# A change to a kernel

A Trainium2 kernel in raw Bass. Each change is traced through the code before it is run; then its result is given, and at the end why.

## The inputs

From the reference program:

~~~python
D_MODEL = 1024
BATCH = 1
SEQ = 256
DEPTH = 2
N_HEADS = 8
HEAD_DIM = D_MODEL // N_HEADS
ROT_DIM = HEAD_DIM // 4
ROPE_THETA = 500000.0
D_FF = ((8 * D_MODEL // 3 + 255) // 256) * 256
MOBA_BLOCK = 256
MOBA_TOPK = 3
MOBA_Q_CHUNK = 64
SB_Q_BLOCK = 128
N_A_LAYERS = DEPTH // 2
N_B_LAYERS = DEPTH - N_A_LAYERS
DEEPNORM_ALPHA = (2.0 * DEPTH) ** 0.25
DEEPNORM_BETA = (8.0 * DEPTH) ** -0.25
LN_EPS = 1e-5
N_SUB = 3
NEG_INF = -1e30
kernel_name = 'yoco_moba_stickbreak_macaron_deepnorm_adaln'
_drawn_inputs = setup_inputs
def setup_inputs(seed: int = 0) -> dict:
    key = jax.random.key(seed)
    ks = jax.random.split(key, 14)
    d, f = D_MODEL, D_FF
    nrm = jax.random.normal
    return {
        'x': nrm(ks[0], (BATCH, SEQ, d), jnp.float32),
        'c': nrm(ks[1], (BATCH, d), jnp.float32),
        'w_ada': nrm(ks[2], (DEPTH, d, 3 * N_SUB * d), jnp.float32) * (0.1 * d ** -0.5),
        'b_ada': nrm(ks[3], (DEPTH, 3 * N_SUB * d), jnp.float32) * 0.01,
        'ln_g': 1.0 + 0.02 * nrm(ks[4], (DEPTH, N_SUB, d), jnp.float32),
        'ln_b': 0.02 * nrm(ks[5], (DEPTH, N_SUB, d), jnp.float32),
        'w_ffn_in': nrm(ks[6], (DEPTH, 2, d, 2 * f), jnp.float32) * d ** -0.5,
        'w_ffn_out': nrm(ks[7], (DEPTH, 2, f, d), jnp.float32) * (f ** -0.5 * DEEPNORM_BETA),
        'w_qkv_a': nrm(ks[8], (N_A_LAYERS, d, 3 * d), jnp.float32) * d ** -0.5,
        'w_q_b': nrm(ks[9], (N_B_LAYERS, d, d), jnp.float32) * d ** -0.5,
        'w_kv_ada': nrm(ks[10], (d, 2 * d), jnp.float32) * (0.1 * d ** -0.5),
        'b_kv_ada': nrm(ks[11], (2 * d,), jnp.float32) * 0.01,
        'w_kv_b': nrm(ks[12], (d, 2 * d), jnp.float32) * d ** -0.5,
        'w_o': nrm(ks[13], (DEPTH, d, d), jnp.float32) * (d ** -0.5 * DEEPNORM_BETA),
    }
def setup_inputs(seed=0):
    import zlib
    import numpy as np
    out = dict(_drawn_inputs(seed))
    spreads = {}
    factors = {'b_ada': 8.0, 'b_kv_ada': 8.0}
    for name, (base, spread) in spreads.items():
        noise = np.random.default_rng([zlib.crc32(name.encode()), seed]).standard_normal(out[name].shape)
        drawn = base * np.exp(spread * noise) if base else spread * noise
        out[name] = __import__('jax').numpy.asarray(drawn.astype(out[name].dtype))
    for name, factor in factors.items():
        out[name] = (out[name] * factor).astype(out[name].dtype)
    return out
~~~

## The kernel

This version passes the check below. Parts that the changes do not touch are left out, as marked.

~~~python
import math
from contextlib import ExitStack
import numpy as np
import concourse.bass as bass
from concourse import mybir
F32 = mybir.dt.float32
F32R = mybir.dt.float32r
BF16 = mybir.dt.bfloat16
ACT = mybir.ActivationFunctionType
ALU = mybir.AluOpType
AX = mybir.AxisListType
P = 128
D = 1024
SEQ = 256
KT = D // P
TT = SEQ // P
HEADS = 8
DH = D // HEADS
ROT = DH // 4
# ... lines 20 to 26 left out
CH = 2048
RAW = 6
STAGED = 8
# ... lines 30 to 47 left out
UNITS = len(ORDER)
# ... lines 49 to 57 left out
        (unit(1, 6), unit(1, 7), 4)]
GATE_OF = [unit(0, 2), unit(0, 5), unit(0, 8), unit(1, 2), unit(1, 5), unit(1, 8)]
# ... lines 60 to 65 stand in the diff
    0, 128, 256, 384, 512, 640, 896, 1152)
C_ALL = 1280
# ... lines 68 to 71 left out
def build(nc, x, c, w_ada, b_ada, ln_g, ln_b, w_ffn_in, w_ffn_out, w_qkv_a, w_q_b,
          w_kv_ada, b_kv_ada, w_kv_b, w_o, consts, out):
    ctx = ExitStack()
    with ctx:
        def sb(name, shape, dt=F32):
            return ctx.enter_context(nc.sbuf_tensor(name, shape, dt))
        def sem(name):
            return ctx.enter_context(nc.semaphore(name))
        raw = sb("raw", [P, RAW, CH])
# ... lines 81 to 85 left out
        x_sb = sb("x_sb", [P, TT, D])
        hT_hi = sb("hT_hi", [P, KT, SEQ], F32R)
        hT_lo = sb("hT_lo", [P, KT, SEQ], F32R)
# ... lines 89 to 94 left out
        b_row = sb("b_row", [P, D])
# ... lines 96 to 99 left out
        modT = sb("modT", [P, UNITS, KT])
# ... lines 101 to 106 left out
        sd = sb("sd", [P, TT])
        rstd = sb("rstd", [P, TT])
# ... lines 109 to 125 left out
        cos_t = cst[0:ROT, C_COS:C_COS + SEQ]
        sin_t = cst[0:ROT, C_SIN:C_SIN + SEQ]
# ... lines 128 to 134 left out
        z = qT[:, :, :].rearrange("p (t h) s -> p t (h s)", t=TT)
        h_fulls = [h_full[:, :, :], tmp[:, 0:1024].rearrange("p (k t) -> p k t", k=KT)]
        psum = ctx.enter_context(nc.psum_tensor("psum", [P, 8, 512], F32))
        gu = [psum[:, 0, :], psum[:, 1, :]]
        misc = [psum[:, 2, :], psum[:, 3, :]]
        misc2 = psum[:, 2:4, :].rearrange("p b n -> p (b n)")
# ... lines 141 to 146 stand in the diff
        w_used = sem("w_used")
        ada_in = [sem(f"ada_in{i}") for i in range(2)]
        staged_in = [sem(f"staged_in{i}") for i in range(2)]
        bias_in = sem("bias_in")
# ... lines 151 to 156 stand in the diff
        c_in = sem("c_in")
        rows_in = sem("rows_in")
# ... lines 159 to 162 left out
        ln_row_in = sem("ln_row_in")
        turned = sem("turned")
        h_act = sem("h_act")
        h_dve = sem("h_dve")
        h_hi_ready = sem("h_hi_ready")
        h_lo_ready = sem("h_lo_ready")
# ... lines 169 to 179 left out
        sd_ready = sem("sd_ready")
        xn_ready = sem("xn_ready")
        x_ready = sem("x_ready")
        out_done = sem("out_done")
# ... lines 184 to 197 left out
        expn_done = sem("expn_done")
        ln1p_done = sem("ln1p_done")
# ... lines 200 to 205 stand in the diff
        def ada_view(w):
            return w.rearrange("(p k) n -> p k n", k=8)
        def columns_chunk(w, start):
            return [rows_by_tile(w)[:, half * 4:half * 4 + 4, bass.ds(start, 256)] for half in range(2)]
        def inner_chunk(w, start):
            return [rows_by_tile(w)[:, :, bass.ds(start + half * DFF, P)] for half in range(2)]
        def rows_chunk(w, start):
            return [rows_by_tile(w[bass.ds(start + half * P, P), :]) for half in range(2)]
        def staged(m):
            if m < RAW:
                return raw[:, m, :].rearrange("p (k n) -> p k n", k=2), raw_in[m]
            return ada[:, m % 2, :, :], staged_in[m % 2]
# ... lines 218 to 221 left out
        def _(sp):
            def load(n, halves, at=None):
                if at is not None or n >= RAW:
                    sp.wait_ge(w_lo_ready, n - RAW + 1 if at is None else at + (n - RAW + 1))
                else:
                    sp.wait_ge(acc_steps, 2 * n + 2)
                for half, src in enumerate(halves):
                    dst = raw[:, n % RAW, half * (CH // 2):(half + 1) * (CH // 2)]
                    sp.dma_start(dst.rearrange("p (k n) -> p k n", n=src.shape[2]), src).then_inc(raw_in[n % RAW], 16)
            def load_step(w_in, w_out, n, s, b=None):
                at, c = (None, 0) if b is None else (6 * b, 512 * b)
# ... lines 233 to 235 left out
            def load_ffn(f):
# ... lines 237 to 242 left out
                if f == 0:
                    sp.dma_start(cst[:, P:], consts[:, P:]).then_inc(cst_in, 16)
                with sp.Fori(0, (STEPS - 1 - peeled) // 2) as b:
# ... lines 246 to 249 left out
                for j in range(4):
                    load(N_WO[layer] + j, rows_chunk(w_o[layer], 256 * j))
# ... lines 252 to 259 stand in the diff
                sp.dma_start(x_sb[:, t, :], x[0, t * P:(t + 1) * P, :]).then_inc(x_in, 16)
            load_ffn(0)
# ... lines 262 to 268 left out
            for n, w, at in PROJ[2]:
                load(n, columns_chunk(w, at))
# ... lines 271 to 279 stand in the diff
                layer, j = ORDER[u]
                w, b = (w_kv_ada, b_kv_ada) if layer == KV else (w_ada[layer], b_ada[layer])
                if u in GATE_OF:
                    g = GATE_OF.index(u)
                    if g:
                        pool.wait_ge(acc_steps, 8 * GATE_OF[g - 1] + 1)
                    else:
                        pool.wait_ge(set_up, 1)
                    pool.dma_start(bias0[0:1, :], b[j * D:(j + 1) * D].rearrange("(a n) -> a n", a=1))\
                        .then_inc(bias_in, 16)
                for q in range(4):
                    pool.wait_ge(acc_steps, 8 * u + 2 * q - 2)
                    pool.dma_start(ada[:, q % 2, :, :],
                                   ada_view(w)[:, 2 * q:2 * q + 2, j * D:(j + 1) * D])\
                        .then_inc(ada_in[q % 2], 16)
            for u in range(STAGED // 4, UNITS):
                load_unit(u)
# ... lines 297 to 303 stand in the diff
            def silu(f, n, s, t, at=0):
                act.wait_ge(w_used, (n + 3 * s - 1 if s else n) + t + 1 + at)
                nc.scalar.activation(silu_t[:, t, :], gu[t][:, 0:SEQ], ACT.Silu).then_inc(silu_ready, 1)
            def inner_hi(f, s, t, turn=0):
                act.wait_ge(a_ready, 2 * STEPS * f + 2 * s + t + 1 + 4 * turn)
                nc.scalar.activation(a_hi[:, s % 2, t, :], a_full[:, t, :], ACT.Copy).then_inc(a_hi_ready, 1)
            def ffn_step(f, n, s, at=0, turn=0):
                for t in range(2):
                    silu(f, n, s, t, at)
                    split_hi(n + 3 * s + 2 + t, at, turn)
                    inner_hi(f, s, t, turn)
                split_hi(n + 3 * s + 4, at, turn)
            def ffn(f):
# ... lines 317 to 319 left out
                with act.Fori(0, LOOPS) as b:
                    for s in (1, 2):
                        ffn_step(f, n, s, at=6 * b, turn=b)
                    if first_unit is not None:
                        keep_unit(b + first_unit)
# ... lines 325 to 328 left out
                split_hi(n + 3 * s + 2)
                inner_hi(f, s, 0)
                silu(f, n, s, 1)
                inner_hi(f, s, 1)
                if f < 3:
# ... lines 334 to 342 stand in the diff
                last.then_inc(mod_ready, 1)
            def load_ln_rows(i):
                if i:
                    act.wait_ge(x_ready, 2 * i)
                act.dma_start(g_row[:, :], ln_g[i // 3, i % 3, :].partition_broadcast(P)).then_inc(ln_row_in, 16)
                act.dma_start(b_row[:, :], ln_b[i // 3, i % 3, :].partition_broadcast(P)).then_inc(ln_row_in, 16)
            def keep_gate(i):
# ... lines 350 to 368 stand in the diff
                nc.scalar.activation(y_tok[t], z[:, t, :], ACT.Square, bias=nmean[:, t:t + 1],
                                     accum_out=sq[:, t:t + 1]).then_inc(sq_ready, 1)
                act.wait_ge(sq_ready, 2 * i + t + 1)
                nc.scalar.activation(sd[:, t:t + 1], sq[:, t:t + 1], ACT.Sqrt, scale=1.0 / D, bias=eps_t[:, 0:1])\
                  .then_inc(sd_ready, 1)
            def norm(i, h, last_chunk):
                deviation(i, 0)
# ... lines 376 to 383 stand in the diff
                nc.scalar.activation(hT_hi[:, h, :], gu[h % 2][:, 0:SEQ], ACT.Copy).then_inc(yT_hi_ready, 1)
            nc.scalar.preload_act_table(ACT.Silu)
# ... lines 386 to 392 left out
            act.wait_ge(c_in, 16)
# ... lines 394 to 406 stand in the diff
            n = N_QKV
            for i in range(8):
                split_hi(n + i + 2)
# ... lines 410 to 412 left out
                if i == 0:
                    act.wait_ge(x_ready, 2)
                nc.scalar.activation((qT, kT)[i // 4][:, 2 * (i % 4):2 * (i % 4) + 2, :],
                                     gu[i % 2].rearrange("p (h t) -> p h t", h=2), ACT.Copy).then_inc(proj_kept, 1)
            nc.scalar.preload_act_table(ACT.Exp)
            def keep_v(i):
                act.wait_ge(w_used, n + 8 + i + 1)
                nc.scalar.activation(v_sb[:, :, 256 * i:256 * i + 256],
                                     gu[i % 2].rearrange("p (t n) -> p t n", t=2), ACT.Copy).then_inc(proj_kept, 1)
            def soft_exp(h):
                act.wait_ge(nmax_ready, h + 1)
                if h >= 2:
                    act.wait_ge(probT_ready, h - 1)
                nc.scalar.activation(prob[:, h % 2, 0:P], y[h % 2][:, 0:P], ACT.Exp, scale=SCALE,
                                     bias=nmx[:, h, 0:1], accum_out=rs[:, h, 0:1])
                nc.scalar.activation(prob[:, h % 2, P:384], y[h % 2][:, P:384], ACT.Exp, scale=SCALE,
                                     bias=nmx[:, h, 1:2], accum_out=rs[:, h, 1:2]).then_inc(exp_done, 1)
            def keep_probT(h):
                act.wait_ge(probT_ready, h + 1)
                nc.scalar.activation(qT[:, h, :], y[2 + h % 2][:, 0:SEQ], ACT.Copy)
# ... lines 433 to 440 stand in the diff
            for h in range(4):
                keep_yT(0, h)
            keep_gate(1)
            split_hi(N_WO[0] + 2)
            keep_yT(0, 4)
            keep_yT(0, 5)
            split_hi(N_WO[0] + 3)
# ... lines 448 to 450 left out
            split_hi(N_WO[0] + 4)
# ... lines 452 to 454 left out
            norm(2, 3, LAST_CHUNK[2])
# ... lines 456 to 464 stand in the diff
                    h_hi(4, 1)
                act.wait_ge(w_used, n + i + 1)
                if i < 4:
                    nc.scalar.activation(kT[:, 2 * i:2 * i + 2, :], gu[i % 2].rearrange("p (h t) -> p h t", h=2),
                                         ACT.Copy).then_inc(proj_kept, 1)
                else:
                    nc.scalar.activation(v_sb[:, :, 256 * (i - 4):256 * (i - 4) + 256],
                                         gu[i % 2].rearrange("p (t n) -> p t n", t=2), ACT.Copy)\
# ... lines 473 to 478 left out
            def stick_logs(h):
                act.wait_ge(z_ready, h + 1)
                if h >= 4:
                    act.wait_ge(pv_ready, HEADS + h - 3)
# ... lines 483 to 490 left out
            for i in range(4):
# ... lines 492 to 496 left out
                if i == 0:
                    act.wait_ge(x_ready, 2 * 3 + 2)
                nc.scalar.activation(qT[:, 2 * i:2 * i + 2, :], gu[i % 2].rearrange("p (h t) -> p h t", h=2),
                                     ACT.Copy, scale=SCALE).then_inc(proj_kept, 1)
# ... lines 501 to 511 left out
            for j in range(1, 3):
                split_hi(N_WO[1] + j + 2)
# ... lines 514 to 520 left out
        def _(dve):
            steps = [0]
            def own(instruction):
                steps[0] += 1
                instruction.then_inc(dve_step, 1)
                dve.wait_ge(dve_step, steps[0])
            def split_lo(n, at=0):
                dve.wait_ge(w_hi_ready, n + at + 1)
                nc.vector.tensor_tensor(w_lo[:, n % SPL, :], raw[:, n % RAW, :], w_hi[:, n % SPL, :].bitcast(F32),
                                        ALU.subtract).then_inc(w_lo_ready, 1)
            def accumulate(u, q, gate_i=None):
# ... lines 532 to 538 stand in the diff
                    src = ada[:, q % 2, :, :]
                    dve.wait_ge(ada_in[q % 2], 32 * u + (16 * (q // 2) + 16 - 8 * STAGED))
# ... lines 541 to 546 stand in the diff
                            nc.vector.tensor_scalar(sums, src[:, r, :], factor, None, ALU.mult).then_inc(acc_steps, 1)
                            continue
                        dve.wait_ge(bias_in, 16 * gate_i + 16)
                        base = bias0[:, :]
                    else:
                        dve.wait_ge(acc_steps, 8 * u + 2 * q + r)
                        base = sums
                    nc.vector.scalar_tensor_tensor(out=sums, in0=src[:, r, :], scalar=factor, in1=base,
                                                   op0=ALU.mult, op1=ALU.add).then_inc(acc_steps, 1)
            def coefficients(i):
                shift, scale, norm_i = H_OF[i]
                dve.wait_ge(mod_ready, kept(scale))
                a, b = coef[:, i, 0, :], coef[:, i, 1, :]
                both = modT[:, shift:scale + 1, :]
                own(nc.vector.tensor_tensor(both, both, biasT[:, BIAS_AT[shift]:BIAS_AT[scale] + 1, :], ALU.add))
                if norm_i is None:
                    nc.vector.tensor_copy(b, modT[:, shift, :])
                    nc.vector.tensor_scalar_add(a, modT[:, scale, :], 1.0).then_inc(coef_ready, 1)
# ... lines 565 to 570 left out
                nc.vector.scalar_tensor_tensor(out=a, in0=modT[:, scale, :], scalar=1.0, in1=g_t,
                                               op0=ALU.add, op1=ALU.mult).then_inc(coef_ready, 1)
            def inner(f, s, t, turn=0):
                dve.wait_ge(silu_ready, 2 * STEPS * f + 2 * s + t + 1 + 4 * turn)
                nc.vector.tensor_tensor(a_full[:, t, :], gu[t][:, SEQ:2 * SEQ], silu_t[:, t, :], ALU.mult)\
                  .then_inc(a_ready, 1)
            def inner_lo(f, s, t, turn=0):
                dve.wait_ge(a_hi_ready, 2 * STEPS * f + 2 * s + t + 1 + 4 * turn)
                nc.vector.tensor_tensor(a_lo[:, s % 2, t, :], a_full[:, t, :], a_hi[:, s % 2, t, :].bitcast(F32),
                                        ALU.subtract).then_inc(a_lo_ready, 1)
# ... lines 581 to 590 left out
            def ffn(f, operands):
                n, i, first_unit = N_FFN[f], NORM_OF_FFN[f], FIRST_UNIT[f]
                ffn_step(f, n, 0)
                with dve.Fori(0, LOOPS) as b:
                    if first_unit is None:
                        for s in (1, 2):
                            ffn_step(f, n, s, at=6 * b, turn=b)
                    else:
                        u = b + first_unit
                        ffn_step(f, n, 1, at=6 * b, turn=b, u=u, parts=((0,), (1,), ()))
                        ffn_step(f, n, 2, at=6 * b, turn=b, u=u, parts=((2,), (3,), ()))
                ffn_step(f, n, STEPS - 2, u=GATE_OF[i], parts=((0, 1), (2,), (3,)), gate_i=i)
# ... lines 603 to 607 left out
                    coefficients(h)
                inner(f, s, 1)
# ... lines 610 to 629 stand in the diff
                own(nc.vector.scalar_tensor_tensor(out=z[:, t, cols], in0=x_sb[:, t, cols], scalar=ALPHA,
                                                   in1=z[:, t, cols], op0=ALU.mult, op1=ALU.add,
                                                   accum_out=total[:, part:part + 1]))
            def residual_first(i):
                dve.wait_ge(gate_ready, i + 1)
                dve.wait_ge(y_ready, 2 * i + 1)
                residual(0, 0, D, 0)
                nc.vector.tensor_scalar(nmean[:, 0:1], total[:, 0:1], -1.0 / D, None, ALU.mult).then_inc(mean_ready, 1)
                dve.wait_ge(y_ready, 2 * i + 2)
                residual(1, 0, D // 2, 1)
            def residual_second(i):
                dve.wait_ge(w_used, LAST_CHUNK[i] + 1)
                residual(1, D // 2, D // 2, 2)
                nc.vector.tensor_scalar(nmean[:, 1:2], total[:, 1:2], total[:, 2:3], -1.0 / D, ALU.add, ALU.mult)\
                  .then_inc(mean_ready, 1)
            def normalise(i, t):
                dve.wait_ge(sd_ready, 2 * i + t + 1)
                own(nc.vector.reciprocal(rstd[:, t:t + 1], sd[:, t:t + 1]))
                for half in range(2):
                    part = z[:, t, half * (D // 2):(half + 1) * (D // 2)]
                    nc.vector.tensor_scalar(part, part, nmean[:, t:t + 1], rstd[:, t:t + 1],
                                            ALU.add, ALU.mult).then_inc(xn_ready, 1)
            def new_x(i, t):
                dve.wait_ge(ln_row_in, 32 * (i + 1))
                dve.wait_ge(xn_ready, 4 * i + 2 * t + 2)
                own(nc.vector.tensor_tensor(x_sb[:, t, :], z[:, t, :], g_row[:, :], ALU.mult))
                nc.vector.tensor_tensor(x_sb[:, t, :], x_sb[:, t, :], b_row[:, :], ALU.add).then_inc(x_ready, 1)
            def norm(i, h, last_chunk):
                residual_first(i)
                normalise(i, 0)
                residual_second(i)
# ... lines 661 to 688 stand in the diff
            nc.vector.memset(bias0[:, :], 0.0).then_inc(set_up, 1)
            dve.wait_ge(cond_ready, 1)
# ... lines 691 to 703 stand in the diff
            n = N_QKV
            def rope(i):
                side = (qT, kT)[i // 4][0:ROT, 2 * (i % 4):2 * (i % 4) + 2, :]
                two = [ROT, 2, SEQ]
# ... lines 708 to 710 left out
                own(nc.vector.tensor_tensor(rope_t.rearrange("p (h t) -> p h t", h=2),
                                            misc[i % 2][0:ROT, :].rearrange("p (h t) -> p h t", h=2),
                                            sin_t.unsqueeze(1).to_broadcast(two), ALU.mult))
                own(nc.vector.tensor_tensor(side, side, cos_t.unsqueeze(1).to_broadcast(two), ALU.mult))
                nc.vector.tensor_tensor(side, side, rope_t.rearrange("p (h t) -> p h t", h=2), ALU.add)\
                  .then_inc(rope_done, 1)
            for i in range(8):
# ... lines 718 to 720 left out
                if i == 0:
                    dve.wait_ge(cst_in, 32)
                    for m, mask in enumerate((ident, causal, strict)):
                        last = nc.vector.tensor_copy(masks[:, m, :], mask)
                    last.then_inc(masks_ready, 1)
                if 2 <= i < 6:
                    accumulate(GATE_OF[1], i - 2, 1)
            def soft_max(h):
                dve.wait_ge(score_ready, h + 1)
                nc.vector.reduce_max(mx[:, h, 0:1], y[h % 2][:, 0:P], AX.X)
                own(nc.vector.reduce_max(mx[:, h, 1:2], y[h % 2][:, P:384], AX.X))
                nc.vector.tensor_scalar(nmx[:, h, :], mx[:, h, :], -SCALE, None, ALU.mult).then_inc(nmax_ready, 1)
            def soft_scale(h):
                dve.wait_ge(exp_done, h + 1)
                own(nc.vector.reciprocal(rinv[:, h, :], rs[:, h, :]))
                nc.vector.tensor_scalar(prob[:, h % 2, 0:P], prob[:, h % 2, 0:P], rinv[:, h, 0:1], None, ALU.mult)
                nc.vector.tensor_scalar(prob[:, h % 2, P:384], prob[:, h % 2, P:384], rinv[:, h, 1:2], None,
                                        ALU.mult).then_inc(prob_ready, 1)
            for i in range(4):
                soft_max(2 * i)
                soft_max(2 * i + 1)
# ... lines 742 to 749 stand in the diff
            split_lo(N_WO[0] + 2)
            keep_yT(0, 4)
# ... lines 752 to 758 left out
            norm(2, 3, LAST_CHUNK[2])
            for i in range(8):
# ... lines 761 to 774 stand in the diff
                if h >= 2:
                    dve.wait_ge(stick_ready, h - 1)
                own(nc.vector.scalar_tensor_tensor(out=sp_t[:, h % 2, :], in0=y[h % 4][:, 0:384], scalar=0.0,
                                                   in1=stick[:, h % 4, :], op0=ALU.max, op1=ALU.add))
                nc.vector.tensor_tensor(sp_t[:, h % 2, 0:P], sp_t[:, h % 2, 0:P], keep, ALU.mult)
                nc.vector.tensor_tensor(sp_t[:, h % 2, SEQ:384], sp_t[:, h % 2, SEQ:384], keep, ALU.mult)\
                  .then_inc(keepsum_ready, 1)
# ... lines 782 to 789 stand in the diff
                    split_lo(N_WO[1] + 2)
            for j in range(1, 3):
# ... lines 792 to 796 left out
        def _(pe):
            def three(dst, stat, mov, start, stop):
                (s_hi, s_lo), (m_hi, m_lo) = stat, mov
                nc.tensor.matmul(dst, s_hi, m_hi, start=start, stop=False)
                nc.tensor.matmul(dst, s_hi, m_lo, start=False, stop=False)
                return nc.tensor.matmul(dst, s_lo, m_hi, start=False, stop=stop)
# ... lines 803 to 808 left out
            def w_rows(n, j, half):
                at = j * 1024 + half * 512
                return w_hi[:, n % SPL, at:at + 512], w_lo[:, n % SPL, at:at + 512]
            def h_all(k):
# ... lines 813 to 823 stand in the diff
            def turn_unit(u, sums=acc):
                pe.wait_ge(acc_steps, 8 * u + 8)
                for k in range(KT):
                    last = nc.tensor.transpose(misc[k // 4][:, (k % 4) * P:(k % 4 + 1) * P],
                                               sums[:, k * P:(k + 1) * P], ident)
                last.then_inc(unit_out, 1)
            def spread_gate(i):
                pe.wait_ge(acc_steps, 8 * GATE_OF[i] + 8)
                for half in range(2):
                    last = nc.tensor.matmul(misc[half], neg_ones[:, :], acc[:, half * 512:(half + 1) * 512],
                                            start=True, stop=True)
                last.then_inc(unit_out, 1)
            def columns_out(n, dst, inner=False, at=0, h=None):
# ... lines 837 to 844 stand in the diff
            def tokens_out(n, dst, signal_first=False):
                pe.wait_ge(w_lo_ready, n + 1)
                for t in range(TT):
                    for k in range(KT):
                        last = three(dst[:, t * 256:(t + 1) * 256], h_tok(k, t), w_wide(n, k),
                                     k == 0, k == KT - 1)
                    if t == 0 and signal_first:
                        last.then_inc(kv_tile_done, 1)
                last.then_inc(w_used, 1)
            def clear(bank):
                nc.tensor.matmul(bank, zeros[:, 0:P], zeros[:, :], start=True, stop=False)
            def stay_busy(times):
                for _ in range(times):
                    nc.tensor.matmul(gu[0], zeros[:, 0:P], zeros[:, :], start=True, stop=True)
            def first_pair(n, h, src, ready, inner=False):
                if src is not None:
                    for t in range(TT):
                        turn_tile(src, t, ready(t))
                        stay_busy(WAIT_PRODUCTS[t])
# ... lines 864 to 867 left out
            def add_rows(n, operand, t, first=False, last=False, halves=(0, 1)):
                for j in range(2):
                    hi, lo = operand(j, t)
                    for half in halves:
                        m = w_rows(n, j, half)
                        dst = y[2 * t + half]
# ... lines 874 to 890 left out
            def in_tile(f, n, s, t, at=0, turn=0):
                pe.wait_ge(a_ready, 2 * STEPS * f + 2 * s + t - 1 + 4 * turn)
# ... lines 893 to 897 left out
            def ffn_out(f, n, s, at=0, turn=0):
                pe.wait_ge(*inner_done(f, s, turn))
# ... lines 900 to 902 left out
            def ffn(f, src, ready):
# ... lines 904 to 919 left out
                pe.wait_ge(mod_ready, kept(GATE_OF[NORM_OF_FFN[f]]))
# ... lines 921 to 925 left out
            def weigh_values(layer, h, first, second):
                if layer == 0:
                    pe.wait_ge(probT_kept, h + 1)
                if h >= 2:
                    pe.wait_ge(yT_lo_ready, HEADS * layer + h - 1)
# ... lines 931 to 935 left out
            def output_rows(layer, j):
                pe.wait_ge(yT_lo_ready, HEADS * layer + 2 * j + 2)
# ... lines 938 to 940 left out
            def output_end(layer):
                last_pair(N_WO[layer] + 2, (heads_pair(2), heads_pair(3)),
                          ((yT_lo_ready, HEADS * layer + 6), (yT_lo_ready, HEADS * layer + 8)))
# ... lines 944 to 946 left out
            for r in range(2):
                last = nc.tensor.transpose(misc[1][:, 48 * r:48 * r + 48], tmp[0:48, r * P:(r + 1) * P],
                                           ident[0:48, 0:48])
            for block_ in range(2):
                last = nc.tensor.transpose(misc[1][:, 96 + 80 * block_:176 + 80 * block_],
                                           tmp[0:80, (2 + block_) * P:(3 + block_) * P], ident[0:80, 0:80])
# ... lines 953 to 965 stand in the diff
                if i >= 2:
                    pe.wait_ge(rope_done, i - 1)
                nc.tensor.matmul(misc[i % 2], rot_m,
# ... lines 969 to 977 left out
            def scores(h):
# ... lines 979 to 985 left out
                nc.tensor.matmul(s[:, SEQ:384], ident_b, causal_b, start=False, stop=True).then_inc(score_ready, 1)
            def turn_probs(h):
# ... lines 988 to 990 left out
                for b in range(3):
                    last = nc.tensor.transpose(y[2 + h % 2][:, b * P:(b + 1) * P], prob[:, h % 2, b * P:(b + 1) * P],
                                               ident)
                last.then_inc(probT_ready, 1)
# ... lines 995 to 1009 left out
            spread_gate(1)
# ... lines 1011 to 1014 left out
            output_end(0)
# ... lines 1016 to 1022 stand in the diff
                pe.wait_ge(proj_kept, 12 + i - 1)
# ... lines 1024 to 1030 left out
            def stick_scores(h):
                s = y[h % 4]
                nc.tensor.matmul(s[:, 0:SEQ], kT[:, h, 0:P], qT[:, h, :], start=True, stop=True)
                nc.tensor.matmul(s[:, SEQ:384], kT[:, h, P:SEQ], qT[:, h, P:SEQ], start=False, stop=True,
                                 skip_group_check=True).then_inc(z_ready, 1)
            def stick_log_weights(h):
                pe.wait_ge(keepsum_ready, h + 1)
                s, first, second = y[h % 4], sp_t[:, h % 2, 0:SEQ], sp_t[:, h % 2, SEQ:384]
                for dst, stat, mov in ((s[:, 0:SEQ], tri, first), (s[:, P:SEQ], neg_ones[:, :], second),
                                       (s[:, SEQ:384], tri, second), (s[:, 0:P], ident_b, strict_b),
                                       (s[:, SEQ:384], ident_b, strict_b)):
                    last = nc.tensor.matmul(dst, stat, mov, start=False, stop=True, skip_group_check=True)
                last.then_inc(stick_ready, 1)
            for h in range(HEADS + 3):
# ... lines 1045 to 1050 left out
                if h < HEADS:
                    pe.wait_ge(proj_kept, 21 + h // 2)
# ... lines 1053 to 1062 stand in the diff
            ffn(3, z, normed(4))
_INS = ["x", "c", "w_ada", "b_ada", "ln_g", "ln_b", "w_ffn_in", "w_ffn_out", "w_qkv_a", "w_q_b",
        "w_kv_ada", "b_kv_ada", "w_kv_b", "w_o"]
def shape_constants():
# ... lines 1067 to 1073 left out
    half = ROT // 2
    freq = np.power(np.float32(500000.0), -np.arange(half, dtype=np.float32) * np.float32(2.0) / np.float32(ROT))
    angle = np.arange(SEQ, dtype=np.float32)[None, :] * freq.astype(np.float32)[:, None]
    for i in range(2):
        a[i * half:(i + 1) * half, C_COS:C_COS + SEQ] = np.cos(angle)
        a[i * half:(i + 1) * half, C_SIN:C_SIN + SEQ] = np.sin(angle)
    for i in range(half):
        a[i + half, C_ROT + i] = -1.0
# ... lines 1082 to 1098 left out
~~~

## The check

Each version is built for the chip and then run in the instruction-level simulator with its race detector on. The run must end, and the outputs must be finite and agree with the reference within bounds. A version can fail by a data race, a semaphore race, a deadlock, NaN or inf, wrong values, a read of memory that it has not written, or a refusal by the build. The simulator fills memory that was never written with NaN and refuses most reads of bytes that still belong to an earlier tile.

## Change 1, to the kernel above

~~~diff
--- before.py
+++ after.py
@@ -60,6 +60,7 @@
 def kept(u):
     return sum(v not in GATE_OF for v in range(u + 1))
 FIRST_UNIT = [unit(0, 3), unit(KV, 0), unit(1, 3), None]
+START_PRODUCTS = (10, 20)
 WAIT_PRODUCTS = (13, 9)
 GATE_W = [0.5, 1.0, 0.5, 0.5, 1.0, 0.5]
 C_ID, C_TRI, C_CAUSAL, C_STRICT, C_KEEP, C_COS, C_SIN, C_ROT = (
@@ -141,6 +142,7 @@
         y = [psum[:, 4 + i, :] for i in range(4)]
         y_tok = [psum[:, 4 + 2 * t:6 + 2 * t, :].rearrange("p b n -> p (b n)") for t in range(TT)]
         tr_bank = [misc, y[0:2]]
+        start_bank = [y[2:4], y[0:2]]
         raw_in = [sem(f"raw_in{i}") for i in range(RAW)]
         w_hi_ready = sem("w_hi_ready")
         w_lo_ready = sem("w_lo_ready")
@@ -151,6 +153,7 @@
         acc_steps = sem("acc_steps")
         unit_out = sem("unit_out")
         mod_ready = sem("mod_ready")
+        second_half_kept = sem("second_half_kept")
         masks_ready = sem("masks_ready")
         cst_in = sem("cst_in")
         x_in = sem("x_in")
@@ -200,6 +203,8 @@
         keepsum_ready = sem("keepsum_ready")
         stick_ready = sem("stick_ready")
         weight_ready = sem("weight_ready")
+        def bank_of(i):
+            return start_bank if i == 0 else tr_bank
         block = ctx.enter_context(nc.Block())
         def rows_by_tile(w):
             return w.rearrange("(k p) n -> p k n", p=P)
@@ -252,8 +257,9 @@
             sp.dma_start(cond[:, :], c.rearrange("a (p k) -> p (a k)", k=8)).then_inc(c_in, 16)
             for m in range(STAGED):
                 dst, landed = staged(m)
-                sp.dma_start(dst, ada_view(w_ada[0])[:, 2 * (m % 4):2 * (m % 4) + 2,
-                                                     1024 * (m // 4):1024 * (m // 4 + 1)]).then_inc(landed, 16)
+                for r in range(2):
+                    sp.dma_start(dst[:, r, :], ada_view(w_ada[0])[:, 2 * (m % 4) + r, D * (m // 4):D * (m // 4 + 1)])\
+                      .then_inc(landed, 16)
                 if m == 3:
                     sp.dma_start(cst[:, 0:P], consts[:, 0:P]).then_inc(cst_in, 16)
             for t in range(TT):
@@ -271,9 +277,11 @@
             load_wo(1)
             load_ffn(3)
             for t in range(TT):
-                sp.wait_ge(x_ready, 2 * 5 + t + 1)
-                sp.dma_start(out[0, t * P:(t + 1) * P, :], x_sb[:, t, :]).then_inc(out_done, 16)
-            sp.wait_ge(out_done, 32)
+                for half in range(2):
+                    sp.wait_ge(x_ready, 2 * 5 + 2 * t + half + 1)
+                    cols = slice(half * (D // 2), (half + 1) * (D // 2))
+                    sp.dma_start(out[0, t * P:(t + 1) * P, cols], x_sb[:, t, cols]).then_inc(out_done, 16)
+            sp.wait_ge(out_done, 64)
         @block.gpsimd
         def _(pool):
             def load_unit(u):
@@ -297,7 +305,7 @@
         @block.scalar
         def _(act):
             def split_hi(n, at=0, turn=0):
-                act.wait_ge(raw_in[n % RAW], 32 * (n // RAW + 1) + 16 + 32 * turn)
+                act.wait_ge(raw_in[n % RAW], 32 * (n // RAW + 2) + 32 * turn)
                 if n >= SPL:
                     act.wait_ge(w_used, n + at - SPL + 1)
                 nc.scalar.activation(w_hi[:, n % SPL, :], raw[:, n % RAW, :], ACT.Copy).then_inc(w_hi_ready, 1)
@@ -334,9 +342,9 @@
                     split_hi(n + 3 * s + 3)
                 nc.scalar.preload_act_table(ACT.Sqrt)
                 keep_gate(NORM_OF_FFN[f])
-            def keep_unit(u):
+            def keep_unit(u, tiles=KT):
                 act.wait_ge(unit_out, u + 1)
-                for k in range(KT):
+                for k in range(tiles):
                     src = misc[k // 4][:, (k % 4) * P:(k % 4 + 1) * P]
                     last = nc.scalar.activation(src, src, ACT.Copy,
                                                 accum_out=modT[:, bass.ds(u, 1), k:k + 1].rearrange("p a k -> p (a k)"))
@@ -350,19 +358,34 @@
                 act.wait_ge(unit_out, GATE_OF[i] + 1)
                 nc.scalar.activation(gate[:, :], misc2, ACT.Copy, scale=-GATE_W[i], bias=GATE_W[i])\
                   .then_inc(gate_ready, 1)
-            def h_modulate(i, t):
+            def h_modulate(i, t, hi_too=False):
                 act.wait_ge(turned, 4 * i + 2 * t + 1)
                 act.wait_ge(coef_ready, i + 1)
                 for k in range(KT // 2):
-                    last = nc.scalar.activation(h_fulls[t][:, k, :], tr_bank[t][0][:, k * P:(k + 1) * P], ACT.Identity,
+                    last = nc.scalar.activation(h_fulls[t][:, k, :], bank_of(i)[t][0][:, k * P:(k + 1) * P], ACT.Identity,
                                                 scale=coef[:, i, 0, k:k + 1], bias=coef[:, i, 1, k:k + 1])
-                last.then_inc(h_act, 1)
+                    if t == 1 and k % 2 == 1:
+                        last.then_inc(h_act, 1)
+                        if hi_too:
+                            h_hi_pair(i, k // 2)
+                if t == 0:
+                    last.then_inc(h_act, 1)
+                elif hi_too:
+                    for pair in (2, 3):
+                        h_hi_pair(i, pair)
             def h_hi(i, t):
-                act.wait_ge(h_act, 2 * i + t + 1)
-                nc.scalar.activation(hT_hi[:, 0:4, t * P:(t + 1) * P], h_fulls[t][:, 0:4, :], ACT.Copy)\
-                  .then_inc(h_hi_ready, 1)
-                act.wait_ge(h_dve, 2 * i + t + 1)
-                nc.scalar.activation(hT_hi[:, 4:8, t * P:(t + 1) * P], h_fulls[t][:, 4:8, :], ACT.Copy)\
+                if t == 1:
+                    for pair in range(4):
+                        h_hi_pair(i, pair)
+                    return
+                act.wait_ge(h_act, 3 * i + 1)
+                nc.scalar.activation(hT_hi[:, 0:4, 0:P], h_fulls[0][:, 0:4, :], ACT.Copy).then_inc(h_hi_ready, 1)
+                act.wait_ge(h_dve, 3 * i + 1)
+                nc.scalar.activation(hT_hi[:, 4:8, 0:P], h_fulls[0][:, 4:8, :], ACT.Copy).then_inc(h_hi_ready, 1)
+            def h_hi_pair(i, pair):
+                act.wait_ge(h_act if pair < 2 else h_dve, 3 * i + 2 + pair % 2)
+                k = 2 * pair
+                nc.scalar.activation(hT_hi[:, k:k + 2, P:SEQ], h_fulls[1][:, k:k + 2, :], ACT.Copy)\
                   .then_inc(h_hi_ready, 1)
             def deviation(i, t):
                 act.wait_ge(mean_ready, 2 * i + t + 1)
@@ -376,8 +399,7 @@
                 h_modulate(h, 0)
                 deviation(i, 1)
                 h_hi(h, 0)
-                h_modulate(h, 1)
-                h_hi(h, 1)
+                h_modulate(h, 1, hi_too=True)
                 split_hi(last_chunk + 2)
             def keep_yT(layer, h):
                 act.wait_ge(pv_ready, HEADS * layer + h + 1)
@@ -394,13 +416,12 @@
             nc.scalar.activation(cond[:, :], cond[:, :], ACT.Silu).then_inc(cond_ready, 1)
             act.wait_ge(rows_turned, 1)
             nc.scalar.activation(rowsT[:, :], misc[1][:, 0:256], ACT.Copy).then_inc(rows_ready, 1)
-            keep_unit(0)
-            keep_unit(1)
-            split_hi(0)
+            keep_unit(0, KT // 2)
+            keep_unit(1, KT // 2)
             h_modulate(0, 0)
             h_hi(0, 0)
-            h_modulate(0, 1)
-            h_hi(0, 1)
+            split_hi(0)
+            h_modulate(0, 1, hi_too=True)
             split_hi(1)
             ffn(0)
             norm(0, 1, LAST_CHUNK[0])
@@ -433,8 +454,8 @@
                 nc.scalar.activation(kT[:, h, 0:P], y[2 + h % 2][:, SEQ:384], ACT.Copy).then_inc(probT_kept, 1)
             for i in range(4):
                 soft_exp(2 * i)
+                soft_exp(2 * i + 1)
                 split_hi(n + 8 + i + 2)
-                soft_exp(2 * i + 1)
                 keep_v(i)
                 keep_probT(2 * i)
                 keep_probT(2 * i + 1)
@@ -456,9 +477,10 @@
             n = N_KV
             for i in range(8):
                 split_hi(n + i + 2)
-                if i == 7:
+                if i == 5:
                     h_modulate(4, 0)
                     h_modulate(4, 1)
+                if i == 7:
                     act.wait_ge(kv_tile_done, 1)
                     h_hi(4, 0)
                     act.wait_ge(w_used, n + 8)
@@ -532,7 +554,6 @@
                 sums = acc[:, :]
                 if isinstance(u, int) and u < STAGED // 4:
                     src, landed = staged(4 * u + q)
-                    dve.wait_ge(landed, 16)
                     if u == 0:
                         sums = acc0
                 else:
@@ -541,6 +562,8 @@
                     if q == 0:
                         dve.wait_ge(unit_out, u)
                 for r in range(2):
+                    if isinstance(u, int) and u < STAGED // 4:
+                        dve.wait_ge(landed, 16 * (r + 1))
                     factor = cond[:, 2 * q + r:2 * q + r + 1]
                     if q == 0 and r == 0:
                         if gate_i is None:
@@ -610,20 +633,37 @@
                 inner_lo(f, s, 1)
                 if f < 3:
                     split_lo(n + 3 * s + 3)
-            def h_modulate(i, t):
+            def h_modulate(i, t, lo_too=False):
                 dve.wait_ge(turned, 4 * i + 2 * t + 2)
                 dve.wait_ge(coef_ready, i + 1)
                 for k in range(KT // 2, KT):
-                    last = nc.vector.tensor_scalar(h_fulls[t][:, k, :], tr_bank[t][1][:, (k - 4) * P:(k - 3) * P],
+                    last = nc.vector.tensor_scalar(h_fulls[t][:, k, :], bank_of(i)[t][1][:, (k - 4) * P:(k - 3) * P],
                                                    coef[:, i, 0, k:k + 1], coef[:, i, 1, k:k + 1], ALU.mult, ALU.add)
-                last.then_inc(h_dve, 1)
+                    if t == 1 and k % 2 == 1:
+                        last.then_inc(h_dve, 1)
+                        if lo_too:
+                            h_lo_pair(i, k // 2 - 2)
+                if t == 0:
+                    last.then_inc(h_dve, 1)
+                elif lo_too:
+                    for pair in (2, 3):
+                        h_lo_pair(i, pair)
             def h_lo(i, t):
+                if t == 1:
+                    for pair in range(4):
+                        h_lo_pair(i, pair)
+                    return
                 for half in range(2):
-                    dve.wait_ge(h_hi_ready, 4 * i + 2 * t + half + 1)
-                    nc.vector.tensor_tensor(hT_lo[:, 4 * half:4 * half + 4, t * P:(t + 1) * P],
-                                            h_fulls[t][:, 4 * half:4 * half + 4, :],
-                                            hT_hi[:, 4 * half:4 * half + 4, t * P:(t + 1) * P].bitcast(F32),
+                    dve.wait_ge(h_hi_ready, 6 * i + half + 1)
+                    nc.vector.tensor_tensor(hT_lo[:, 4 * half:4 * half + 4, 0:P],
+                                            h_fulls[0][:, 4 * half:4 * half + 4, :],
+                                            hT_hi[:, 4 * half:4 * half + 4, 0:P].bitcast(F32),
                                             ALU.subtract).then_inc(h_lo_ready, 1)
+            def h_lo_pair(i, pair):
+                dve.wait_ge(h_hi_ready, 6 * i + 2 + pair + 1)
+                k = 2 * pair
+                nc.vector.tensor_tensor(hT_lo[:, k:k + 2, P:SEQ], h_fulls[1][:, k:k + 2, :],
+                                        hT_hi[:, k:k + 2, P:SEQ].bitcast(F32), ALU.subtract).then_inc(h_lo_ready, 1)
             def residual(t, c0, width, part):
                 cols = slice(c0, c0 + width)
                 own(nc.vector.tensor_tensor(z[:, t, cols], y_tok[t][:, cols], gate[:, cols], ALU.mult))
@@ -661,28 +701,38 @@
                 h_modulate(h, 0)
                 normalise(i, 1)
                 h_lo(h, 0)
-                h_modulate(h, 1)
-                h_lo(h, 1)
+                h_modulate(h, 1, lo_too=True)
                 new_x(i, 0)
                 split_lo(last_chunk + 2)
                 new_x(i, 1)
             def last_norm(i):
-                def scaled(t):
-                    dve.wait_ge(sd_ready, 2 * i + t + 1)
-                    own(nc.vector.reciprocal(rstd[:, t:t + 1], sd[:, t:t + 1]))
+                def centred(t):
                     own(nc.vector.scalar_tensor_tensor(out=z[:, t, :], in0=z[:, t, :], scalar=nmean[:, t:t + 1],
                                                        in1=g_row[:, :], op0=ALU.add, op1=ALU.mult))
-                    nc.vector.scalar_tensor_tensor(out=x_sb[:, t, :], in0=z[:, t, :], scalar=rstd[:, t:t + 1],
-                                                   in1=b_row[:, :], op0=ALU.mult, op1=ALU.add).then_inc(x_ready, 1)
+                def scaled(t):
+                    own(nc.vector.reciprocal(rstd[:, t:t + 1], sd[:, t:t + 1]))
+                    for half in range(2):
+                        cols = slice(half * (D // 2), (half + 1) * (D // 2))
+                        nc.vector.scalar_tensor_tensor(out=x_sb[:, t, cols], in0=z[:, t, cols], scalar=rstd[:, t:t + 1],
+                                                       in1=b_row[:, cols], op0=ALU.mult, op1=ALU.add)\
+                          .then_inc(x_ready, 1)
                 residual_first(i)
+                dve.wait_ge(ln_row_in, 32 * (i + 1))
+                dve.wait_ge(sd_ready, 2 * i + 1)
+                centred(0)
                 residual_second(i)
-                dve.wait_ge(ln_row_in, 32 * (i + 1))
                 scaled(0)
+                dve.wait_ge(sd_ready, 2 * i + 2)
+                centred(1)
                 scaled(1)
             def keep_yT(layer, h):
                 dve.wait_ge(yT_hi_ready, HEADS * layer + h + 1)
                 nc.vector.tensor_tensor(hT_lo[:, h, :], gu[h % 2][:, 0:SEQ], hT_hi[:, h, :].bitcast(F32),
                                         ALU.subtract).then_inc(yT_lo_ready, 1)
+            def keep_second_half(u):
+                dve.wait_ge(unit_out, u + 1)
+                nc.vector.reduce_sum(modT[:, u, KT // 2:KT], misc[1].rearrange("p (k n) -> p k n", n=P), AX.X)\
+                  .then_inc(second_half_kept, 1)
             nc.vector.memset(eps_t[:, :], EPS)
             nc.vector.memset(neg_ones[:, :], -1.0)
             nc.vector.memset(zeros[:, :], 0.0)
@@ -691,13 +741,16 @@
             for u in range(2):
                 for q in range(4):
                     accumulate(u, q)
+                    if u == 1 and q == 0:
+                        keep_second_half(0)
+            keep_second_half(1)
             dve.wait_ge(rows_ready, 1)
+            dve.wait_ge(second_half_kept, 2)
             coefficients(0)
-            for t in range(TT):
-                h_modulate(0, t)
+            h_modulate(0, 0)
+            h_lo(0, 0)
             split_lo(0)
-            for t in range(TT):
-                h_lo(0, t)
+            h_modulate(0, 1, lo_too=True)
             split_lo(1)
             ffn(0, (1,))
             norm(0, 1, LAST_CHUNK[0])
@@ -742,8 +795,8 @@
                 if i == 0:
                     rope(7)
                 soft_scale(2 * i)
+                soft_scale(2 * i + 1)
                 split_lo(n + 8 + i + 2)
-                soft_scale(2 * i + 1)
             coefficients(2)
             for h in range(4):
                 keep_yT(0, h)
@@ -761,14 +814,17 @@
                 split_lo(N_KV + i + 2)
                 if i == 2:
                     coefficients(4)
-            for t in range(TT):
-                h_modulate(4, t)
+                if i == 5:
+                    for t in range(TT):
+                        h_modulate(4, t)
             for t in range(TT):
                 h_lo(4, t)
             ffn(2, (5,))
             norm(3, 5, LAST_CHUNK[3])
             for i in range(4):
                 split_lo(N_Q + i + 2)
+                if i < 3:
+                    accumulate(GATE_OF[4], i, 4)
             coefficients(6)
             def stick_sums(h):
                 dve.wait_ge(ln1p_done, h + 1)
@@ -782,8 +838,8 @@
             for h in range(HEADS + 3):
                 if h < HEADS:
                     stick_sums(h)
-                    if h % 2 == 1:
-                        accumulate(GATE_OF[4], h // 2, 4)
+                if h == 1:
+                    accumulate(GATE_OF[4], 3, 4)
                 if h >= 3:
                     keep_yT(1, h - 3)
                 if h == 4:
@@ -813,11 +869,11 @@
                 return hT_hi[:, k, :], hT_lo[:, k, :]
             def h_tok(k, t):
                 return hT_hi[:, k, t * P:(t + 1) * P], hT_lo[:, k, t * P:(t + 1) * P]
-            def turn_tile(src, t, ready=None):
+            def turn_tile(src, t, ready=None, banks=tr_bank):
                 for k in range(KT):
                     if ready and k % 4 == 0:
                         pe.wait_ge(ready[0], ready[1] + k // 4)
-                    last = nc.tensor.transpose(tr_bank[t][k // 4][:, (k % 4) * P:(k % 4 + 1) * P],
+                    last = nc.tensor.transpose(banks[t][k // 4][:, (k % 4) * P:(k % 4 + 1) * P],
                                                src[:, t, k * P:(k + 1) * P], ident)
                     if k % 4 == 3:
                         last.then_inc(turned, 1)
@@ -837,8 +893,8 @@
                 pe.wait_ge(w_lo_ready, n + at + 1)
                 for j in range(2):
                     for k in range(KT):
-                        if h is not None and j == 0 and k % 4 == 0:
-                            pe.wait_ge(h_lo_ready, 4 * h + 3 + k // 4)
+                        if h is not None and j == 0 and k % 2 == 0:
+                            pe.wait_ge(h_lo_ready, 6 * h + 3 + k // 2)
                         last = three(dst[:, j * SEQ:(j + 1) * SEQ], w_cols(n, k, j, inner), h_all(k),
                                      k == 0, k == KT - 1)
                 last.then_inc(w_used, 1)
@@ -953,13 +1009,14 @@
             last.then_inc(rows_turned, 1)
             pe.wait_ge(rows_ready, 1)
             turn_unit(0, acc0)
+            pe.wait_ge(x_in, 16 * TT)
+            turn_tile(x_sb, 0, banks=start_bank)
+            turn_tile(x_sb, 1, banks=start_bank)
+            stay_busy(START_PRODUCTS[0])
             pe.wait_ge(mod_ready, 1)
+            pe.wait_ge(second_half_kept, 1)
             turn_unit(1)
-            pe.wait_ge(mod_ready, 2)
-            pe.wait_ge(x_in, 16 * TT)
-            turn_tile(x_sb, 0)
-            turn_tile(x_sb, 1)
-            stay_busy(10)
+            stay_busy(START_PRODUCTS[1])
             ffn(0, None, None)
             def rotate(i):
                 pe.wait_ge(proj_kept, i + 1)
@@ -1016,7 +1073,7 @@
             ffn(1, z, normed(1))
             first_pair(N_KV, 3, z, normed(2))
             for i in range(2, 8):
-                if i == 7:
+                if i == 4:
                     pe.wait_ge(x_ready, 2 * 2 + 2)
                     turn_tile(x_sb, 0)
                     turn_tile(x_sb, 1)
@@ -1053,10 +1110,11 @@
                     stick_scores(h)
                 if 2 <= h <= HEADS + 1:
                     stick_log_weights(h - 2)
+                if h == HEADS:
+                    spread_gate(4)
                 if h >= 3:
                     pe.wait_ge(weight_ready, h - 2)
                     weigh_values(1, h - 3, stick[:, (h - 3) % 4, 0:SEQ], stick[:, (h - 3) % 4, SEQ:384])
-            spread_gate(4)
             for j in range(2):
                 output_rows(1, j)
             output_end(1)
~~~

### Trace

1. The hunks in order.
- `START_PRODUCTS`; `start_bank = [y[2:4], y[0:2]]` (banks 6,7 and 4,5); semaphore `second_half_kept`; `bank_of`.
- SP: each staged chunk becomes two DMAs, both `.then_inc(landed, 16)`; the output goes out as four half tiles with `out_done` 64.
- ACT: the `split_hi` threshold; `keep_unit` with `tiles`; `h_modulate`/`h_hi` in pairs; new orders at the start, in the softmax and in the KV loop.
- DVE: a wait per `r` in `accumulate`; `h_modulate`/`h_lo` in pairs; `last_norm`; `keep_second_half`; moved `accumulate(GATE_OF[4], ...)`.
- PE: `turn_tile` with `banks`; `h_lo_ready` at 6 per input; the start order; KV turn at i == 4; `spread_gate(4)` at h == 8.

2. Pair counters. Tile 0 gives one `h_act` and tile 1 two, so input i covers 3i+1 to 3i+3. `3 * i + 2 + pair % 2` gives 3i+2 for pairs 0 and 2, and 3i+3 for pairs 1 and 3, on `h_act` or `h_dve` by side. DVE signals k=5 as 3i+2 and k=7 as 3i+3, which match. `h_hi_ready` rises by 2+4: tile 0 waits 6i+1 and 6i+2, pairs wait 6i+3 to 6i+6. PE waits `6 * h + 3 + k // 2`: for h=0, 3,4,5,6; for h=5, 33 to 36. All agree.

3. Can the interleaved pairs deadlock? ACT issues k=0,1, pair 0, k=2,3, pair 1, then waits for DVE's pair 2. DVE issues k=4,5, then its `h_lo_pair` 0 waits on ACT's pair 0, which needs only ACT's own work. DVE then issues k=6,7. Pair 2 of ACT needs k=5, already issued. No cycle.

4. Raw counts. A staged slot now receives 32, then 32 per chunk. `32 * (n // RAW + 2)` is 64 for n=0, 96 for n=6. The old form was 48 for n=0, so the full totals match. `staged_in` gets 32 from m=6 or 7.

5. The staged waits inside a chunk. SP runs `for r in range(2): sp.dma_start(dst[:, r, :], ...).then_inc(landed, 16)` with no wait between, so for m=0 both DMAs can be in flight on `raw_in[0]`. DVE runs `dve.wait_ge(landed, 16 * (r + 1))`, so r=0 waits for 16 while the total coming is 32, and then reads `src[:, 0, :]`. Does 16 mean that the first DMA landed?
The page "DMA: Bandwidth & Descriptors" of the Trainium skill says that each DMA's 16 is a sum of separate increments from independent engines, and that two DMAs in flight on one semaphore can let the earlier wait pass before the earlier DMA has wholly landed. Each copy has 128 partitions, so k=16. Fifteen increments of r=0 plus one of r=1 make 16 while one engine's partitions of r=0 are still absent.
Is anything else ordering the two? The r=1 DMA waits on nothing. The same queue does not help, since that page says completion is not FIFO per issuing engine. So the wait at 16 can be met by different increments. This does not close.

6. Do printed waits of the earlier kernel have the same form? `x_in` is waited at `16 * TT`, even before tile 0 alone; `ln_row_in` at `32 * (i + 1)`, before only `g_row` is read; `raw_in` for both halves at once. In `load_unit` the second `ada_in[q % 2]` DMA waits `acc_steps` 8u+2q-2, which follows the reading of the earlier chunk. `cst_in` has a second DMA in `load_ffn(0)`, but the lines around it and PE's first wait are left out. None of the printed waits picks one of two unordered DMAs.

7. Start sequence. PE waits `rows_ready`, then `turn_unit(0, acc0)` writes banks 2,3. ACT reduces k=0..3 in bank 2; DVE's `keep_second_half(0)` reads bank 3. There is no shared bank. `turn_unit(1)` waits `mod_ready` 1 and `second_half_kept` 1, covering both readers. x is turned into banks 6,7 and 4,5, and `bank_of(0)` reads those. The reduction views `misc[1]` as [P, 4, 128] and writes [P, 4] into `modT[:, u, 4:8]`, legal for VectorE.

8. The removed `pe.wait_ge(mod_ready, 2)`: can PE overwrite misc too early? DVE's `coefficients(0)` waits `mod_ready` 2, after `dve.wait_ge(second_half_kept, 2)`; `h_lo_ready` follows from it. `columns_out` with h given waits that up to 6 before finishing its product. The call for `ffn(0)` is left out, but the first pair needs hT, so this order is expected.
Does DVE's `keep_second_half(0)` stall a cycle? It waits `unit_out` 1, which needs `acc_steps` 8 and `rows_ready`, none dependent on unit 1. No.

9. `last_norm`. `centred(0)` runs after `sd_ready` 11, so ACT's Square has read `z[:, 0, :]`. It waits `ln_row_in` 192 before reading `g_row`. `own` orders z before `scaled`. `x_ready` goes 10 to 11,12,13,14; SP waits 11,12,13,14, on disjoint halves. `out_done` totals 4*16 = 64.

10. KV loop. PE at i=4 waits `x_ready` 6 and writes banks 2,3 and 4,5; `turned` goes 17 to 20, as ACT and DVE wait at i=5. PE's i=4 needs `proj_kept` 15, signalled by ACT before i=5. `h_fulls` is free, since `new_x(2, 1)` follows `h_modulate(3, 1, lo_too=True)` on DVE. hT is still written only after `kv_tile_done` and `w_used`, n+8. The lines between i=4 and 7 on PE are partly left out.

11. Gate 4. q=0..2 follow `split_lo(N_Q + i + 2)`, q=3 at h=1, so `acc_steps` reaches 8*GATE_OF[4]+8 before PE's `spread_gate(4)` at h=8. The stick scores use `y`, banks 4 to 7, and the spread writes banks 2,3. No printed conflict.
Softmax: `soft_exp(2i+1)` waits `nmax_ready` 2i+2, given by `soft_max` before any scaling, and for i≥1 `probT_ready` 2i, from the previous pair. DVE scales both before its split, in step with ACT. The PE order is left out, and the printed lines show no cycle.

12. Weighing. Pair counts, banks, final norm and gate moves close. The remaining fault is in step 5, met first at m=0: `landed` at 16 does not identify the r=0 DMA. A detector that checks which increments can meet a wait should report a semaphore race at once, before any value matters. The doubt is whether the simulator treats two DMAs of one SP queue as completing in order; in that case the rest is expected to pass. The forecast is a semaphore race on `raw_in[0]`.

Verdict before the run: it fails with a semaphore race (chance of passing: 35 in 100).

### Result

The version failed with a semaphore race.

~~~text
SemaphoreRace: DVE (I-2047) waits for semaphore $100 raw_in0 >= 16, which can be met by SP (I-53) (incremented it to 16) and also by SP (I-54) (incremented it to 32): on hardware the wait may pass after either.
~~~

## Trying a fix

Step 5 found this: I-2047 is the DVE wait for 16, while I-53 and I-54 are SP's two copies of the first chunk on `raw_in0`. Each half needs its own semaphore, on all eight staged chunks; waiting for 32 would give up the separate start.

~~~diff
--- before.py
+++ after.py
@@ -150,4 +150,5 @@
         ada_in = [sem(f"ada_in{i}") for i in range(2)]
         staged_in = [sem(f"staged_in{i}") for i in range(2)]
+        second_in = [sem(f"second_in{m}") for m in range(STAGED)]
         bias_in = sem("bias_in")
         acc_steps = sem("acc_steps")
@@ -260,5 +261,5 @@
                 for r in range(2):
                     sp.dma_start(dst[:, r, :], ada_view(w_ada[0])[:, 2 * (m % 4) + r, D * (m // 4):D * (m // 4 + 1)])\
-                      .then_inc(landed, 16)
+                      .then_inc(second_in[m] if r else landed, 16)
                 if m == 3:
                     sp.dma_start(cst[:, 0:P], consts[:, 0:P]).then_inc(cst_in, 16)
@@ -306,5 +307,5 @@
         def _(act):
             def split_hi(n, at=0, turn=0):
-                act.wait_ge(raw_in[n % RAW], 32 * (n // RAW + 2) + 32 * turn)
+                act.wait_ge(raw_in[n % RAW], 32 * (n // RAW + 1) + 16 + 32 * turn)
                 if n >= SPL:
                     act.wait_ge(w_used, n + at - SPL + 1)
@@ -564,5 +565,5 @@
                 for r in range(2):
                     if isinstance(u, int) and u < STAGED // 4:
-                        dve.wait_ge(landed, 16 * (r + 1))
+                        dve.wait_ge(second_in[4 * u + q] if r else landed, 16)
                     factor = cond[:, 2 * q + r:2 * q + r + 1]
                     if q == 0 and r == 0:
~~~

Each staged wait for 16 now has only one copy that can meet it before the slot is reused, and reuse waits on `acc_steps`. A `raw_in` slot gets 16 from staging again, so `split_hi` returns to 48 for the first weight chunk. Eight more semaphores must fit the 256 on the core, of which some are reserved. A pass is likely; the main risk is a second fault in the reordered parts, where several lines are left out. Chance of passing: 84 in 100.

The patched version passed the check.

The run confirms that separate semaphores for the second halves remove the reported race and that the restored `split_hi` count agrees with them; the patched version was not run on a chip. The patch cures the fault: the same wait can now be met by one copy alone. It keeps both copies in flight and the per-half waits on all eight staged chunks, at the price of eight semaphores. A semaphore of its own for each half is not the only cure: SP could also wait for the first copy before it issues the second, but then the two would not be in flight together. The check reports no other wait.

## Why change 1 failed

The deciding rule is that a wait identifies a DMA only if increments of another cannot stand in for its own, and sharing a queue does not ensure that. The message applies it, and the page named in step 5 agrees. Before the change each staged chunk was one DMA, and reuse of its slot waited on `acc_steps`.

The fault is one that a chip could meet: by that page the wait can pass while part of the half r = 0 is absent, so DVE could read stale bytes (not run).

The trace in hindsight. The forecast was right, and step 5 decided it. Step 12's doubt, whether the checker takes two DMAs of one SP queue as completing in order, is settled for I-53 and I-54: it does not. Step 8 rests partly on the left-out `ffn(0)` lines and step 11 on the left-out PE order. Step 6 left the first `cst_in` wait open, and step 10 noted missing PE lines. The patched version keeps those parts and passed, which supports their closing in the simulator.

To carry over. When one DMA is split into two that share a completion semaphore, check each wait below their total: unless the increments of the second are ordered after that wait, or after those of the first, that wait does not identify the first, even on one queue.
